# A change to a kernel

A Trainium2 kernel in Tile. Each change is traced through the code before it is run; then its result is given, and at the end why.

## The inputs

From the reference program:

~~~python
D_MODEL = 2048
BATCH = 1
SEQ = 256
DEPTH = 1
DIL_PAIRS = ((128, 1), (512, 4), (2048, 16))
N_GROUPS = len(DIL_PAIRS)
A_HEADS = 8
A_HEAD_DIM = 128
A_WIDTH = A_HEADS * A_HEAD_DIM
A_SPAN = 128
A_BLOCK = 128
G_HEADS = 4
G_DK = D_MODEL // 2
G_DV = D_MODEL
G_HK = G_DK // G_HEADS
G_HV = G_DV // G_HEADS
G_RANK = 16
G_TAU = 16.0
G_CHUNK = 64
N_BUCKETS = 32
MAX_DIST = 2048
D_FF = 5632
CONV_W = 3
LN_EPS = 1e-5
ALPHA = (2 * DEPTH) ** 0.25
BETA = (8 * DEPTH) ** -0.25
IN_SIZES = (A_WIDTH,) * (3 * N_GROUPS) + (G_DK, G_DK, G_DV, G_DV, G_RANK, D_MODEL, D_MODEL)
IN_COLS = sum(IN_SIZES)
kernel_name = 'hybrid_dilated_gla_convffn'
_drawn_inputs = setup_inputs
def setup_inputs(seed: int = 0) -> dict:
    key = jax.random.key(seed)
    ks = jax.random.split(key, 20)
    def nrm(k, shape, scale):
        return jax.random.normal(k, shape, jnp.float32) * scale
    L = DEPTH
    return {
        'x': nrm(ks[0], (BATCH, SEQ, D_MODEL), 1.0),
        'w_in': nrm(ks[1], (L, D_MODEL, IN_COLS), D_MODEL ** -0.5),
        'gla_gate_w': nrm(ks[2], (L, G_RANK, G_DK), G_RANK ** -0.5),
        'gla_gate_b': nrm(ks[3], (L, G_DK), 0.1),
        'gla_norm_g': 1.0 + nrm(ks[4], (L, G_HV), 0.02),
        'w_proj_a': nrm(ks[5], (L, A_WIDTH, D_MODEL), A_WIDTH ** -0.5),
        'w_proj_b': nrm(ks[6], (L, G_DV, D_MODEL), G_DV ** -0.5),
        'w_out': nrm(ks[7], (L, D_MODEL, D_MODEL), BETA * D_MODEL ** -0.5),
        'rel_bias': nrm(ks[8], (N_BUCKETS, N_GROUPS * A_HEADS), 0.5),
        'ln1_g': 1.0 + nrm(ks[9], (L, D_MODEL), 0.02),
        'ln1_b': nrm(ks[10], (L, D_MODEL), 0.02),
        'ffn_w_gate': nrm(ks[11], (L, D_MODEL, D_FF), D_MODEL ** -0.5),
        'ffn_w_up': nrm(ks[12], (L, D_MODEL, D_FF), D_MODEL ** -0.5),
        'ffn_conv_w': nrm(ks[13], (L, CONV_W, D_FF), CONV_W ** -0.5),
        'ffn_conv_b': nrm(ks[14], (L, D_FF), 0.02),
        'ffn_w_down': nrm(ks[15], (L, D_FF, D_MODEL), BETA * D_FF ** -0.5),
        'ln2_g': 1.0 + nrm(ks[16], (L, D_MODEL), 0.02),
        'ln2_b': nrm(ks[17], (L, D_MODEL), 0.02),
    }
def setup_inputs(seed=0):
    import zlib
    import numpy as np
    out = dict(_drawn_inputs(seed))
    spreads = {}
    factors = {'gla_gate_w': 3.372,
     'gla_gate_b': 8.0,
     'gla_norm_g': 23.999,
     'ln1_g': 2.671,
     'ln1_b': 2.724,
     'ffn_conv_b': 8.0,
     'ln2_g': 8.409,
     'ln2_b': 8.202,
     'rel_bias': 3.457}
    for name, (base, spread) in spreads.items():
        noise = np.random.default_rng([zlib.crc32(name.encode()), seed]).standard_normal(out[name].shape)
        drawn = base * np.exp(spread * noise) if base else spread * noise
        out[name] = __import__('jax').numpy.asarray(drawn.astype(out[name].dtype))
    for name, factor in factors.items():
        out[name] = (out[name] * factor).astype(out[name].dtype)
    return out
~~~

## The kernel

This version passes the check below.

~~~python
import math
from contextlib import ExitStack
import numpy as np
import concourse.bass as bass
import concourse.tile as tile
from concourse import mybir
from concourse._compat import with_exitstack
from concourse.masks import make_identity
F32 = mybir.dt.float32
F32R = mybir.dt.float32r
AF = mybir.ActivationFunctionType
ALU = mybir.AluOpType
AX = mybir.AxisListType
P = 128
S = 256
D = 2048
NH = 8
HD = 128
GH = 4
DFF = 5632
NF = DFF // P
RANK = 16
CH = 64
DILS = (1, 4, 16)
SPAN = 128
NBUCKET = 32
MAXDIST = 2048
EPS = 1e-5
ALPHA = 2.0 ** 0.25
TAU = 16.0
NEG = -1e30
FSPLIT = (20, 20, 4)
C_GQ = 9216
C_GK = C_GQ + 1024
C_GV = C_GK + 1024
C_GR = C_GV + 2048
C_GL = C_GR + 2048
C_MA = C_GL + RANK
C_MB = C_MA + D
P_GB = 0
P_NG = 8
P_L1G = 12
P_L1B = 28
P_CW = 44
P_CB = P_CW + 3 * NF
NPAR = P_CB + NF
@with_exitstack
def hybrid_layer(ctx: ExitStack, tc: tile.TileContext, wp, xt, wgl, gw, par, relb, onehot, ln2, out):
    nc = tc.nc
    cpool = ctx.enter_context(tc.tile_pool(name="cpool", bufs=1))
    wpool = ctx.enter_context(tc.tile_pool(name="wpool", bufs=2))
    bpool = ctx.enter_context(tc.tile_pool(name="bpool", bufs=1))
    tpool = ctx.enter_context(tc.tile_pool(name="tpool", bufs=2))
    psm = ctx.enter_context(tc.tile_pool(name="psm", bufs=4, space=bass.MemoryType.PSUM))
    psx = ctx.enter_context(tc.tile_pool(name="psx", bufs=4, space=bass.MemoryType.PSUM))
    dpool = ctx.enter_context(tc.tile_pool(name="dpool", bufs=1, space=bass.MemoryType.DRAM))
    ACT_LN_EXP = "natural_log_exp_and_others"
    def act_set(name, after):
        with tc.issue_after(after.ins):
            nc.scalar.preload_act_table_set(name)
    loaded = nc.scalar.preload_act_table_set(ACT_LN_EXP)
    n_blk = [0]
    def blk(name, dt=F32):
        n_blk[0] += 1
        return bpool.tile([P, 512], dt, tag="blk", name=f"{name}_{n_blk[0]}", bufs=NBLK)
    def tmp(name, dt=F32):
        n_blk[0] += 1
        return tpool.tile([P, S], dt, tag="tmp", name=f"{name}_{n_blk[0]}", bufs=NTMP)
    def big(name, shape, dt=F32):
        n_blk[0] += 1
        return tpool.tile([P, *shape], dt, tag="big", name=f"{name}_{n_blk[0]}", bufs=7)
    def few(name, n, bufs=4):
        n_blk[0] += 1
        return tpool.tile([P, n], F32, tag=name, name=f"{name}_{n_blk[0]}", bufs=bufs)
    def bank(name):
        n_blk[0] += 1
        return psx.tile([P, 512], F32, tag="psx", name=f"{name}_{n_blk[0]}")
    def mbank(name):
        n_blk[0] += 1
        return psm.tile([P, 512], F32, tag="psm", name=f"{name}_{n_blk[0]}")
    one = cpool.tile([P, 1], F32, name="one")
    nc.vector.memset(one, 1.0)
    eps = cpool.tile([P, 1], F32, name="eps")
    nc.gpsimd.memset(eps, EPS)
    n_piece = [0]
    def split(hi, lo, src, engine=nc.vector):
        nc.scalar.activation(hi, src, AF.Copy)
        engine.tensor_tensor(lo, src, hi.bitcast(F32), op=ALU.subtract)
    def piece_in_blocks(i, on_pool=None):
        ws = []
        if on_pool is not None:
            raws = wpool.tile([P, 2048], F32, tag="raw", name=f"raw_{i}", bufs=3)
            nc.sync.dma_start(raws, wp[i])
        for c in range(4):
            cols = slice(c * 512, (c + 1) * 512)
            if on_pool is None:
                raw = blk("braw")
                nc.sync.dma_start(raw, wp[i, :, cols])
            else:
                raw = raws[:, cols]
            ws.append((blk("bhi", F32R), blk("blo", F32R)))
            split(*ws[-1], raw, nc.gpsimd if c in (on_pool or ()) else nc.vector)
        return ws
    def piece(before=(None,)):
        i = n_piece[0]
        n_piece[0] += 1
        raw = wpool.tile([P, 2048], F32, tag="raw", name=f"raw_{i}", bufs=3)
        hi = wpool.tile([P, 2048], F32R, tag="whi", name=f"whi_{i}")
        lo = wpool.tile([P, 2048], F32R, tag="wlo", name=f"wlo_{i}")
        n = 2048 // len(before)
        for k, f in enumerate(before):
            if f is not None:
                f()
            c = slice(k * n, (k + 1) * n)
            nc.sync.dma_start(raw[:, c], wp[i, :, c])
            split(hi[:, c], lo[:, c], raw[:, c])
        return hi, lo
    side = []
    def pump(n=1):
        for _ in range(n):
            if side:
                side.pop(0)()
    def drain():
        while side:
            side.pop(0)()
    def xtiles(name):
        return [bpool.tile([P, 4, 512], F32R, tag="xhl", name=f"{name}_{j}", bufs=4) for j in range(4)]
    X = xtiles("x")
    def load_x(j):
        def f():
            xr = blk("xraw")
            nc.sync.dma_start(xr, xt[:, j * 512 : (j + 1) * 512])
            k = slice(2 * (j % 2), 2 * (j % 2) + 2)
            xv = xr.rearrange("p (k t) -> p k t", k=2)
            split(X[j // 2][:, k, :S], X[j // 2][:, k, S:], xv)
        return f
    def xkc(xs, kc):
        return xs[kc // 4][:, kc % 4, :]
    def b_tile(name, parts, opnd, nk):
        ps = mbank(name)
        for kc in range(nk):
            hi, lo = parts(kc)
            xo = opnd(kc)
            nc.tensor.matmul(ps, hi, xo, start=(kc == 0), stop=False)
            nc.tensor.matmul(ps[:, S:], lo, xo[:, :S], start=False, stop=(kc == nk - 1))
        return ps
    def b16(name, opnd, cuts=1):
        hi, lo = piece((None,) * cuts)
        sl = lambda kc: (hi[:, kc * P : (kc + 1) * P], lo[:, kc * P : (kc + 1) * P])
        return b_tile(name, sl, opnd, 16)
    def b16_three(names, opnd, second):
        by_cols = lambda hi, lo: lambda kc: [a[:, kc * P : (kc + 1) * P] for a in (hi, lo)]
        ws = [by_cols(*piece((None,) * 4))]
        by_blk = lambda b: lambda kc: [a[:, (kc % 4) * P : (kc % 4 + 1) * P] for a in b[kc // 4]]
        ws.append(by_blk(second))
        ws.append(by_blk(piece_in_blocks(n_piece[0] + 1, (0, 1))))
        n_piece[0] += 2
        pss = [mbank(n) for n in names]
        for kc in range(16):
            xo = opnd(kc)
            for w, ps in zip(ws, pss):
                h, l = w(kc)
                nc.tensor.matmul(ps, h, xo, start=(kc == 0), stop=False)
                nc.tensor.matmul(ps[:, S:], l, xo[:, :S], start=False, stop=(kc == 15))
        return pss
    def halves(a):
        return a.rearrange("p (a c) -> p a c", a=2)
    def evacuate(name, pss, parts=False):
        out = []
        for ps in pss:
            if parts:
                two = blk(name, F32R), blk(name, F32R)
                split(*two, ps)
                out.append(two)
            else:
                out.append(blk(name))
                nc.scalar.activation(out[-1], ps, AF.Copy)
        return out
    def b_sum(ps, dst):
        a = tmp("pa")
        nc.scalar.activation(a, ps[:, :S], AF.Copy)
        nc.vector.tensor_tensor(dst, ps[:, S:], a, op=ALU.add)
    def a_part(ps, xo, hi, lo, t, first, last):
        xh = xo[:, t * P : (t + 1) * P]
        xl = xo[:, S + t * P : S + (t + 1) * P]
        nc.tensor.matmul(ps, xh, hi, start=first, stop=False)
        nc.tensor.matmul(ps, xh, lo, start=False, stop=False)
        nc.tensor.matmul(ps, xl, hi, start=False, stop=last)
    def a_chunk(name, opnd, nk, first=None, n_pump=1):
        pss = [mbank(f"{name}_t{t}") for t in range(2)]
        for k0 in range(0, nk, 4):
            hi, lo = piece(first(k0 // 4)) if first else piece()
            for k in range(4):
                kc = k0 + k
                w = slice(k * 512, (k + 1) * 512)
                for t in range(2):
                    a_part(pss[t], opnd(kc), hi[:, w], lo[:, w], t, kc == 0, kc == nk - 1)
            pump(n_pump)
        return pss
    def a_pair_by_half(name, opnd, second):
        hi, lo = piece()
        n_piece[0] += 1
        cols = [slice(k * 512, (k + 1) * 512) for k in range(4)]
        pcs = [[(hi[:, c], lo[:, c]) for c in cols], second]
        pss = [[mbank(f"{name}_t{t}") for t in range(2)] for _ in pcs]
        for t in range(2):
            for ws, ps in zip(pcs, pss):
                for k in range(4):
                    a_part(ps[t], opnd(k), *ws[k], t, k == 0, k == 3)
        return pss
    xop = lambda kc: xkc(X, kc)
    ident = cpool.tile([P, P], F32, name="ident")
    make_identity(nc, ident)
    prm = cpool.tile([P, NPAR], F32, name="prm")
    nc.gpsimd.dma_start(prm, par)
    pc = lambda c: prm[:, c : c + 1]
    ones = cpool.tile([P, P], F32, name="ones")
    nc.gpsimd.memset(ones, 1.0)
    rmask = cpool.tile([P, 512], F32, name="rmask")
    nc.gpsimd.memset(rmask, 1.0)
    nc.gpsimd.memset(rmask.rearrange("p (c t) -> p c t", t=CH)[:, :, 0:1], 0.0)
    gbufs = []
    for i in range(3):
        g = cpool.tile([P, S + 2], F32, name=f"gbuf{i}")
        nc.gpsimd.memset(g[:, 0:2], 0.0)
        gbufs.append(g)
    bvs = dpool.tile([NH, 3, 384], F32, name="bvs")
    bvd = dpool.tile([NH, 3, 32, 384], F32, name="bvd")
    rb = cpool.tile([NBUCKET + 1, 24], F32, name="rb")
    nc.sync.dma_start(rb, relb)
    def distances(g):
        o = blk("oh")[: NBUCKET + 1, :384]
        nc.sync.dma_start(o, onehot[:, g * 384 : (g + 1) * 384])
        def f():
            pb = bank("pbias")
            nc.tensor.matmul(pb[:NH, :384], rb[:, g * NH : (g + 1) * NH], o, start=True, stop=True)
            bv = blk("bv")
            nc.vector.tensor_copy(bv[:NH, :384], pb[:NH, :384])
            nc.sync.dma_start(bvs[:, g], bv[:NH, :384])
        return f
    def copies():
        nc.sync.dma_start(bvd, bvs[:, :, None, :].to_broadcast([NH, 3, 32, 384]))
    side.extend([lambda: None] * 4 + [distances(g) for g in range(3)] + [copies])
    scale = HD ** -0.5
    YA = [None] * NH
    def attend(h, qk, vs, hp, hv):
        st = {}
        def bias():
            T = big("bias", (3, S))
            r = bvd[h]
            for q in range(0, P, 32):
                src = bass.AP(r.tensor, r.offset + 127 - q, [[383, 32], [32 * 384, 3], [1, S]])
                nc.gpsimd.dma_start(T[q : q + 32], src)
            st["T"] = T
        def scores(g):
            def f():
                if not g:
                    st["s"] = blk("s0")[:, :384], big("s1", (768,))
                q, k = (x[hp] for x in qk[g])
                for t in range(2):
                    n = (t + 1) * P
                    ps = bank("ps")
                    nc.tensor.matmul(ps[:, : 2 * n], q[:, t * P : (t + 1) * P], halves(k)[:, :, :n], start=True, stop=False)
                    nc.tensor.matmul(ps[:, n : 2 * n], q[:, S + t * P : S + (t + 1) * P], k[:, :n], start=False, stop=True)
                    s = st["s"][t][:, g * n : (g + 1) * n]
                    for part, rest in ((ps[:, n : 2 * n], st["T"][:, g, S - n :]), (ps[:, :n], s)):
                        nc.vector.scalar_tensor_tensor(s, part, scale, rest, op0=ALU.mult, op1=ALU.add)
            return f
        def soft(t):
            def f():
                s = st["s"][t]
                nm = few("nm", 1)
                nc.vector.tensor_reduce(nm, s, axis=AX.X, op=ALU.max, negate=True)
                l = few("l", 1)
                nc.scalar.activation(s, s, AF.Exp, bias=nm, accum_out=l)
                rl = few("rl", 1)
                nc.vector.reciprocal(rl, l)
                nc.vector.tensor_scalar_mul(s, s, rl)
            return f
        def turn(g):
            def f():
                pt = bank("ppt")
                s0, s1 = st["s"]
                nc.tensor.transpose(pt[:, 0:P], s0[:, g * P : (g + 1) * P], ident)
                for kt in range(2):
                    c = g * S + kt * P
                    nc.tensor.transpose(pt[:, (kt + 1) * P : (kt + 2) * P], s1[:, c : c + P], ident)
                p = big("pT", (2, 384), F32R)
                split(p[:, 0], p[:, 1], pt[:, :384])
                st["p", g] = p
            return f
        def mix(g):
            def f():
                if not g:
                    st["po"] = bank("po")
                po, p = st["po"], st["p", g]
                v0, v1 = ([a[:, hv * P : (hv + 1) * P] for a in vs[g][t]] for t in range(2))
                nc.tensor.matmul(po, v0[0], p[:, :, :S], start=(g == 0), stop=False)
                nc.tensor.matmul(po[:, S:], v0[1], p[:, 0, :S], start=False, stop=False)
                nc.tensor.matmul(halves(po)[:, :, P:], v1[0], p[:, :, S:], start=False, stop=False)
                nc.tensor.matmul(po[:, S + P :], v1[1], p[:, 0, S:], start=False, stop=(g == 2))
                if g == 2:
                    f32 = tmp("yaf")
                    b_sum(po, f32)
                    y = blk("ya", F32R)
                    split(y[:, :S], y[:, S:], f32)
                    YA[h] = y
            return f
        return bias, [scores(g) for g in range(3)], [soft(0), soft(1), turn(0), turn(1), mix(0), turn(2), mix(1), mix(2)]
    def both(a, b):
        for x, y in zip(a, b):
            side.extend([x, y])
    for half in range(2):
        vs = []
        for g in range(3):
            starts = None
            if half == 0 and g == 0:
                starts = lambda j: [load_x(2 * j), None, load_x(2 * j + 1), None]
            with tc.issue_after(loaded.ins):
                pss = a_chunk("v", xop, 16, starts, n_pump=1 + half)
            vs.append(evacuate("v", pss, parts=True))
        for pr in range(2):
            qk = []
            st = [attend(4 * half + 2 * pr + j, qk, vs, j, 2 * pr + j) for j in range(2)]
            for g in range(3):
                two = []
                for which in range(2):
                    hl = []
                    for j in range(2):
                        ps = b16("qk", xop)
                        f = tmp("qkf")
                        b_sum(ps, f)
                        hl.append(blk("qk", F32R))
                        split(hl[j][:, :S], hl[j][:, S:], f)
                        pump()
                    two.append(hl)
                qk.append(two)
                if not g:
                    both(st[0][:1], st[1][:1])
                both(st[0][1][g : g + 1], st[1][1][g : g + 1])
            both(st[0][2], st[1][2])
    GK, GQ, GV = [], [], []
    for dst in (GK, GQ):
        for h in range(GH):
            b = blk("gqk")
            for j in range(2):
                ps = b16("gqk", xop)
                b_sum(ps, b[:, j * S : (j + 1) * S])
                pump(2)
            dst.append(b)
    drain()
    glr = tmp("glr")
    nc.gpsimd.dma_start(glr, wgl)
    glh = tmp("glh", F32R)
    gll = tmp("gll", F32R)
    split(glh, gll, glr)
    places = [slice(r, r + RANK) for r in (0, 32, 64)]
    stack = slice(0, 64 + RANK)
    gws = []
    for j in range(2):
        w = blk("gws")
        nc.gpsimd.memset(w[stack], 0.0)
        for r in places:
            nc.gpsimd.dma_start(w[r], gw[:, j * 512 : (j + 1) * 512])
        gws.append(blk("gwp", F32R))
        nc.scalar.activation(gws[j][stack], w[stack], AF.Copy)
        r = places[1]
        nc.vector.tensor_tensor(gws[j][r], w[r], gws[j][r].bitcast(F32), op=ALU.subtract)
    gl = tmp("gl")
    nc.gpsimd.memset(gl[stack], 0.0)
    pg = bank("pgl")
    for kc in range(16):
        w = slice(kc * RANK, (kc + 1) * RANK)
        xo = xop(kc)
        nc.tensor.matmul(pg[:RANK], glh[:, w], xo, start=(kc == 0), stop=False)
        nc.tensor.matmul(pg[:RANK, S:], gll[:, w], xo[:, :S], start=False, stop=(kc == 15))
    nc.scalar.activation(gl[:RANK], pg[:RANK, :S], AF.Copy)
    nc.vector.tensor_tensor(gl[:RANK], pg[:RANK, S:], gl[:RANK], op=ALU.add)
    for r in places[1:]:
        nc.sync.dma_start(gl[r], gl[:RANK])
    glp = tmp("glp", F32R)
    nc.scalar.activation(glp[stack], gl[stack], AF.Copy)
    r = places[2]
    nc.vector.tensor_tensor(glp[r], gl[r], glp[r].bitcast(F32), op=ALU.subtract)
    O = [None] * 8
    def gla(h):
        st = {}
        def gate():
            pz = bank("pz")
            z = blk("gz")
            for j in range(2):
                dt = 2 * h + j
                c = slice(j * S, (j + 1) * S)
                nc.tensor.matmul(pz[:, c], gws[h // 2][stack, (dt % 4) * P : (dt % 4 + 1) * P], glp[stack], start=True, stop=True)
                nc.scalar.activation(z[:, c], pz[:, c], AF.Identity, bias=pc(P_GB + dt))
            a = blk("ga")
            nc.scalar.activation(a, z, AF.Abs)
            nc.scalar.activation(a, a, AF.Exp, scale=-1.0)
            nc.scalar.activation(a, a, AF.Ln, bias=one)
            nc.vector.scalar_tensor_tensor(z, z, 0.0, a, op0=ALU.min, op1=ALU.subtract)
            c = blk("gc")
            nc.vector.tensor_tensor_scan(c, rmask, z, 0.0, op0=ALU.mult, op1=ALU.add)
            st["c"] = c
        def decay():
            c = st["c"]
            e1 = blk("ge1")
            nc.scalar.activation(e1, c, AF.Exp, scale=1.0 / TAU)
            e2 = blk("ga")
            nc.scalar.activation(e2, c, AF.Exp, scale=-1.0 / TAU)
            c4 = c.rearrange("p (n t) -> p n t", t=CH)
            d = blk("gz")
            d4 = d.rearrange("p (n t) -> p n t", t=CH)
            last = c4[:, :, CH - 1 : CH].to_broadcast([P, 8, CH])
            nc.vector.tensor_tensor(d4, last, c4, op=ALU.subtract)
            nc.scalar.activation(d, d, AF.Exp, scale=1.0 / TAU)
            st["e1"], st["e2"], st["e3"] = e1, e2, d
        def keys():
            q, k = GQ[h], GK[h]
            e1, e2, e3 = st["e1"], st["e2"], st["e3"]
            nc.vector.scalar_tensor_tensor(q, q, 256.0 ** -0.5, e1, op0=ALU.mult, op1=ALU.mult)
            xk = [big("xk", (2, 3, 2, CH)) for _ in range(2)]
            grp = lambda g: xk[g // 3][:, :, g % 3]
            v = lambda a: a.rearrange("p (j n t) -> p j n t", j=2, t=CH)
            k4, i4, n4, e14 = v(k), v(e2), v(e3), v(e1)
            tt = lambda o, a, b: nc.vector.tensor_tensor(o, a, b, op=ALU.mult)
            tt(grp(0), k4[:, :, 0:2], i4[:, :, 0:2])
            tt(grp(3), k4[:, :, 2:4], i4[:, :, 2:4])
            nc.scalar.activation(grp(1)[:, :, 1], grp(0)[:, :, 1], AF.Copy)
            nc.scalar.activation(grp(4)[:, :, 1], grp(3)[:, :, 1], AF.Copy)
            tt(grp(1)[:, :, 0], k4[:, :, 0], n4[:, :, 0])
            tt(grp(2)[:, :, 1], k4[:, :, 1], n4[:, :, 1])
            tt(grp(4)[:, :, 0], k4[:, :, 2], n4[:, :, 2])
            l1 = e14[:, :, 1, CH - 1 : CH].to_broadcast([P, 2, CH])
            l2 = e14[:, :, 2, CH - 1 : CH].to_broadcast([P, 2, CH])
            tt(grp(2)[:, :, 0], grp(1)[:, :, 0], l1)
            qx = tmp("qx")
            q4, qx4 = v(q), qx.rearrange("p (j n t) -> p j n t", j=2, t=CH)
            nc.scalar.activation(qx4[:, :, 0], q4[:, :, 2], AF.Copy)
            tt(qx4[:, :, 1], q4[:, :, 3], l2)
            st["qx"] = qx
            st["xk"] = xk
        def att():
            xk, q, qx = st["xk"], GQ[h], st["qx"]
            pa = bank("patt")
            for grp, c, n, col in ((0, 0, 1, 0), (1, 1, 1, 64), (2, 2, 2, 128), (3, 2, 1, 256), (4, 3, 1, 320)):
                for j in range(2):
                    x = qx[:, j * P : (j + 1) * P] if n == 2 else q[:, j * S + c * CH : j * S + (c + 1) * CH]
                    nc.tensor.matmul(
                        pa[:, col : col + n * CH],
                        xk[grp // 3][:, j, grp % 3].rearrange("p a t -> p (a t)"),
                        x, start=(j == 0), stop=(j == 1),
                    )
            a = blk("att")
            nc.scalar.activation(a[:, :384], pa[:, :384], AF.Copy)
            av = a.rearrange("p (b c) -> p b c", b=2)[:, :, :P]
            nc.gpsimd.affine_select(
                av, av, [[0, 2], [1, P]], ALU.is_ge, 0.0, base=0, channel_multiplier=-1
            )
            st["a"] = a
        def outs():
            a = st["a"]
            pos, sqs = [], []
            for pr in range(2):
                po = bank("pgo")
                for j in range(2):
                    e = slice((2 * pr + j) * P, (2 * pr + j + 1) * P)
                    nc.tensor.matmul(po[:, j * S : (j + 1) * S], GV[h][0][:, e], a[:, :S], start=True, stop=False)
                    nc.tensor.matmul(po[:, j * S + P : (j + 1) * S], GV[h][1][:, e], a[:, S:384], start=False, stop=True)
                sq = blk("sq")
                nc.scalar.activation(sq, po, AF.Square)
                pos.append(po)
                sqs.append(sq)
            nc.vector.tensor_tensor(sqs[0], sqs[0], sqs[1], op=ALU.add)
            ss = tmp("pa")
            nc.vector.tensor_tensor(ss, sqs[0][:, :S], sqs[0][:, S:], op=ALU.add)
            pn = bank("pn")
            nc.tensor.matmul(pn[:, :S], ones, ss, start=True, stop=True)
            rs = tmp("rs")
            nc.scalar.activation(rs, pn[:, :S], AF.Ln, scale=1.0 / 512, bias=eps)
            nc.scalar.activation(rs, rs, AF.Exp, scale=-0.5)
            rb2 = rs[:, None, :].to_broadcast([P, 2, S])
            for pr in range(2):
                o = blk("o")
                nc.vector.tensor_tensor(
                    o.rearrange("p (j t) -> p j t", j=2), pos[pr].rearrange("p (j t) -> p j t", j=2), rb2, op=ALU.mult
                )
                O[2 * h + pr] = o
        return [gate, decay, keys, att], outs
    for h in range(GH):
        stages, o = gla(h)
        side.extend(stages)
        GV.append(evacuate("gv", a_chunk("gv", xop, 16, n_pump=2)))
        side.append(o)
    drain()
    YP = []
    yop = lambda kc: YA[kc]
    for i in range(8):
        hi, lo = piece()
        b = blk("yp")
        for j in range(2):
            sl = lambda kc, j=j: (
                hi[:, kc * S + j * P : kc * S + (j + 1) * P],
                lo[:, kc * S + j * P : kc * S + (j + 1) * P],
            )
            ps = b_tile("yp", sl, yop, 8)
            b_sum(ps, b[:, j * S : (j + 1) * S])
        YP.append(b)
    OB = []
    for e in range(16):
        ps = b16("gr", xop)
        g = tmp("gr")
        b_sum(ps, g)
        sg = tmp("sg")
        nc.scalar.activation(sg, g, AF.Sigmoid)
        nc.vector.scalar_tensor_tensor(sg, sg, pc(P_NG + e % 4), g, op0=ALU.mult, op1=ALU.mult)
        j = slice((e % 2) * S, (e % 2 + 1) * S)
        nc.vector.tensor_tensor(sg, sg, O[e // 2][:, j], op=ALU.mult)
        o = blk("ob", F32R)
        split(o[:, :S], o[:, S:], sg)
        OB.append(o)
    YH = []
    oop = lambda kc: OB[kc]
    for d in range(16):
        j = slice((d % 2) * S, (d % 2 + 1) * S)
        y = tmp("y")
        for br in range(2):
            ps = b16("m", xop)
            m = tmp("gr")
            b_sum(ps, m)
            sg = tmp("sg")
            gated = nc.scalar.activation(sg, m, AF.Sigmoid)
            if br == 0:
                nc.vector.tensor_tensor(y, sg, YP[d // 2][:, j], op=ALU.mult)
            else:
                pb = b16("pb", oop)
                yb = tmp("yb")
                b_sum(pb, yb)
                nc.vector.tensor_tensor(yb, yb, sg, op=ALU.mult)
                nc.vector.tensor_tensor(y, y, yb, op=ALU.add)
        o = blk("yh", F32R)
        split(o[:, :S], o[:, S:], y)
        YH.append(o)
    act_set(ACT_LN_EXP, gated)
    R = []
    s1 = blk("s12")
    cen = tmp("cen")
    hop = lambda kc: YH[kc]
    r_of = lambda d: R[d // 2][:, (d % 2) * S : (d % 2 + 1) * S]
    def residual(d):
        if d % 2 == 0:
            R.append(blk("r"))
        xo = xop(d)
        r = r_of(d)
        nc.gpsimd.tensor_tensor(r, xo[:, :S].bitcast(F32), xo[:, S:].bitcast(F32), op=ALU.add)
        if d:
            nc.vector.scalar_tensor_tensor(r, r, ALPHA, cen, op0=ALU.mult, op1=ALU.subtract)
    for d in range(16):
        if d == 8:
            up0 = piece_in_blocks(n_piece[0] + 9)
        if d == 0:
            residual(0)
        r = r_of(d)
        ps = b16("wo", hop, 4 if d == 15 else 1)
        if d == 0:
            nc.vector.scalar_tensor_tensor(r, r, ALPHA, ps[:, :S], op0=ALU.mult, op1=ALU.add)
            nc.vector.tensor_tensor(r, r, ps[:, S:], op=ALU.add)
            pm = bank("pcen")
            nc.tensor.matmul(pm[:, :S], ones, r, start=True, stop=True)
            nc.scalar.activation(cen, pm[:, :S], AF.Copy, scale=1.0 / P)
            nc.vector.tensor_tensor(r, r, cen, op=ALU.subtract)
            nc.vector.tensor_copy(s1[:, :S], r)
            nc.scalar.activation(s1[:, S:], r, AF.Square)
            residual(1)
            residual(2)
            continue
        if d < 14:
            residual(d + 2)
        nc.vector.tensor_tensor(r, r, ps[:, :S], op=ALU.add)
        nc.vector.tensor_tensor(r, r, ps[:, S:], op=ALU.add)
        sq = tmp("sg")
        nc.scalar.activation(sq, r, AF.Square)
        if d < 15:
            nc.gpsimd.tensor_tensor(s1[:, :S], s1[:, :S], r, op=ALU.add)
            nc.gpsimd.tensor_tensor(s1[:, S:], s1[:, S:], sq, op=ALU.add)
    pn = [bank("pln") for _ in range(2)]
    for p, c in zip(pn, (0, S)):
        nc.tensor.matmul(p[:, :S], ones, s1[:, c : c + S], start=True, stop=False)
    nc.tensor.matmul(pn[0][:, :S], ones, r, start=False, stop=True)
    summed = nc.tensor.matmul(pn[1][:, :S], ones, sq, start=False, stop=True)
    m2 = tmp("m2")
    nc.scalar.activation(m2, pn[0][:, :S], AF.Square, scale=1.0 / D)
    mu = tmp("mu")
    nc.scalar.activation(mu, pn[0][:, :S], AF.Copy, scale=1.0 / D)
    nc.vector.scalar_tensor_tensor(m2, pn[1][:, :S], 1.0 / D, m2, op0=ALU.mult, op1=ALU.subtract)
    nc.scalar.activation(m2, m2, AF.Ln, bias=eps)
    nc.scalar.activation(m2, m2, AF.Exp, scale=-0.5)
    keep = bank("keep")
    with tc.issue_after(summed.ins):
        for _ in range(4):
            nc.tensor.matmul(keep, ones, s1, start=True, stop=True)
    X1 = xtiles("x1")
    for d in range(16):
        (nc.vector if d < 4 else nc.gpsimd).tensor_tensor(r_of(d), r_of(d), mu, op=ALU.subtract)
    for d in range(16):
        r, hi, lo = r_of(d), X1[d // 4][:, d % 4, :S], X1[d // 4][:, d % 4, S:]
        b = pc(P_L1B + d)
        nc.vector.scalar_tensor_tensor(r, r, pc(P_L1G + d), m2, op0=ALU.mult, op1=ALU.mult)
        main = nc.scalar.activation(hi, r, AF.Identity, bias=b)
        if d == 11:
            held = main
        nc.vector.scalar_tensor_tensor(lo, r, b, hi.bitcast(F32), op0=ALU.add, op1=ALU.subtract)
    for d in range(16):
        nc.scalar.activation(r_of(d), r_of(d), AF.Identity, bias=pc(P_L1B + d))
    ACC = [[blk("acc") for _ in range(4)] for _ in range(2)]
    def back(n, t):
        def f():
            pt = bank("pback")
            for j in range(4):
                d = 4 * n + j
                src = R[d // 2][:, (d % 2) * S + t * P : (d % 2) * S + (t + 1) * P]
                nc.tensor.transpose(pt[:, j * P : (j + 1) * P], src, ident)
            nc.scalar.activation(ACC[t][n], pt, AF.Copy, scale=ALPHA)
        return f
    side.extend(back(n, t) for n in range(4) for t in range(2))
    G2, B2 = [], []
    f0 = 0
    x1op = lambda kc: xkc(X1, kc)
    stats = [tpool.tile([P, 4, 6], F32, tag=f"st{t}", name=f"st{t}", bufs=1) for t in range(2)]
    for part, nf in enumerate(FSPLIT):
        last = part == len(FSPLIT) - 1
        H = []
        if last:
            for which, dst in ((0, G2), (1, B2)):
                for n in range(4):
                    b = blk("ln2")
                    src = ln2[which : which + 1, n * 512 : (n + 1) * 512].to_broadcast([P, 512])
                    nc.gpsimd.dma_start(b, src)
                    dst.append(b)
            last_piece = piece_in_blocks(n_piece[0] + 2 * nf + 3)
        for f in range(f0, f0 + nf):
            if f == 0:
                early = dict(zip("gun", b16_three(("fg", "fu", "fg"), x1op, up0)))
            ps = early["g"] if f == 0 else early["n"] if f == 1 else b16("fg", x1op)
            g = gbufs[f % 3]
            b_sum(ps, g[:, 2:])
            c = tmp("gr")
            w = lambda i: pc(P_CW + i * NF + f)
            nc.scalar.activation(c, g[:, 0:S], AF.Identity, scale=w(0), bias=pc(P_CB + f))
            nc.vector.scalar_tensor_tensor(c, g[:, 1 : S + 1], w(1), c, op0=ALU.mult, op1=ALU.add)
            nc.vector.scalar_tensor_tensor(c, g[:, 2 : S + 2], w(2), c, op0=ALU.mult, op1=ALU.add)
            sg = tmp("sg")
            gated = nc.scalar.activation(sg, c, AF.Silu)
            if f == 1:
                with tc.issue_after(held.ins):
                    ps = b16("fu", x1op, 1)
            else:
                ps = early["u"] if f == 0 else b16("fu", x1op)
            u = tmp("yb")
            b_sum(ps, u)
            nc.vector.tensor_tensor(u, u, sg, op=ALU.mult)
            hb = blk("h", F32R)
            split(hb[:, :S], hb[:, S:], u)
            H.append(hb)
            pump()
        drain()
        hk = lambda kc: H[kc]
        for n in range(0, 4, 2):
            if last and n == 2:
                two = a_pair_by_half("wd", hk, last_piece)
            else:
                two = [a_chunk("wd", hk, nf) for _ in range(2)]
            for t in range(2):
                for i in range(2):
                    a = ACC[t][n + i]
                    nc.vector.tensor_tensor(a, a, two[i][t], op=ALU.add)
                    if last:
                        nc.vector.bn_stats(stats[t][:, n + i, :], a)
        f0 += nf
    act_set(ACT_LN_EXP, gated)
    norm = []
    for t in range(2):
        mv = few("mv", 2, 2)
        nc.vector.bn_aggr(mv, stats[t].rearrange("p a b -> p (a b)"))
        rs = few("rs1", 1, 2)
        nc.scalar.activation(rs, mv[:, 1:2], AF.Ln, bias=eps)
        nc.scalar.activation(rs, rs, AF.Exp, scale=-0.5)
        ms = few("ms", 1, 2)
        nc.vector.scalar_tensor_tensor(ms, mv[:, 0:1], -1.0, rs, op0=ALU.mult, op1=ALU.mult)
        norm.append((mv[:, 0:1], rs, ms))
    for t in range(2):
        mean, rs, ms = norm[t]
        for n in range(4):
            a = ACC[t][n]
            o = out[t * P : (t + 1) * P, n * 512 : (n + 1) * 512]
            if n == 0:
                nc.scalar.activation(a, a, AF.Identity, scale=rs, bias=ms)
                nc.gpsimd.tensor_tensor(a, a, G2[n], op=ALU.mult)
                nc.gpsimd.tensor_tensor(a, a, B2[n], op=ALU.add)
            else:
                nc.vector.scalar_tensor_tensor(a, a, mean, G2[n], op0=ALU.subtract, op1=ALU.mult)
                nc.vector.scalar_tensor_tensor(a, a, rs, B2[n], op0=ALU.mult, op1=ALU.add)
            (nc.scalar if (t, n) == (1, 0) else nc.sync).dma_start(o, a)
NBLK = 38
NTMP = 14
def _by_rows(w, c, n):
    k = w.shape[0] // P
    return w[:, c : c + n].reshape(k, P, n).transpose(1, 0, 2).reshape(P, k * n)
def _pieces(w_in, w_proj_a, w_proj_b, w_out, gate, up, down):
    out = []
    b = lambda w, c: out.append(_by_rows(w, c, P))
    def a(w, c):
        for k in range(0, w.shape[0], 512):
            out.append(_by_rows(w[k : k + 512], c, 512))
    for half in range(2):
        for g in range(3):
            a(w_in, g * 3072 + 2048 + half * 512)
        for pr in range(2):
            for g in range(3):
                for which in range(2):
                    for j in range(2):
                        b(w_in, g * 3072 + which * 1024 + (4 * half + 2 * pr + j) * P)
    for c in (C_GK, C_GQ):
        for i in range(8):
            b(w_in, c + i * P)
    for h in range(GH):
        a(w_in, C_GV + h * 512)
    for i in range(8):
        out.append(_by_rows(w_proj_a, i * S, S))
    for i in range(16):
        b(w_in, C_GR + i * P)
    for d in range(16):
        b(w_in, C_MA + d * P)
        b(w_in, C_MB + d * P)
        b(w_proj_b, d * P)
    for d in range(16):
        b(w_out, d * P)
    f0 = 0
    for nf in FSPLIT:
        for f in range(f0, f0 + nf):
            b(gate, f * P)
            b(up, f * P)
        for n in range(4):
            a(down[f0 * P : (f0 + nf) * P], n * 512)
        f0 += nf
    return np.stack(out)
def _bucket_rows():
    out = np.zeros((NBUCKET + 1, 3, 384), np.float32)
    dist = np.arange(SPAN + 1, dtype=np.int64)
    half = NBUCKET // 2
    for g, dil in enumerate(DILS):
        d = dil * dist
        big = half + (
            np.log(np.maximum(d, 1).astype(np.float32) / np.float32(half))
            / np.float32(math.log(MAXDIST / half)) * np.float32(NBUCKET - half)
        ).astype(np.int32)
        bucket = np.where(d < half, d, np.minimum(big, NBUCKET - 1))
        out[NBUCKET, g] = NEG
        for off in range(SPAN + 1):
            j = 255 - dil * off
            if j >= 0:
                out[bucket[off], g, j] = 1.0
                out[NBUCKET, g, j] = 0.0
    return out.reshape(NBUCKET + 1, 3 * 384)
def _columns(v):
    return v.reshape(-1, P).T
def _layout(i):
    f = lambda k: np.asarray(i[k])
    w_in = f("w_in")[0]
    cw = f("ffn_conv_w")[0]
    par = np.concatenate(
        [_columns(f("gla_gate_b")[0]), _columns(f("gla_norm_g")[0]), _columns(f("ln1_g")[0]), _columns(f("ln1_b")[0])]
        + [_columns(cw[k]) for k in range(3)] + [_columns(f("ffn_conv_b")[0])],
        axis=1,
    )
    return {
        "wp": _pieces(
            w_in, f("w_proj_a")[0], f("w_proj_b")[0], f("w_out")[0],
            f("ffn_w_gate")[0], f("ffn_w_up")[0], f("ffn_w_down")[0],
        ),
        "xt": f("x")[0].T.reshape(16, P, S).transpose(1, 0, 2).reshape(P, 16 * S),
        "wgl": _by_rows(w_in, C_GL, RANK),
        "gw": f("gla_gate_w")[0],
        "par": par,
        "relb": np.concatenate([f("rel_bias"), np.ones((1, 24), np.float32)]),
        "onehot": _bucket_rows(),
        "ln2": np.stack([f("ln2_g")[0], f("ln2_b")[0]]),
    }
def kernel(**inputs):
    import concourse.bacc as bacc
    from concourse.bass_utils import run_bass_kernel_spmd
    nc = bacc.Bacc("TRN2", target_bir_lowering=False, num_devices=1)
    arrays, args = {}, []
    for name, a in _layout(inputs).items():
        a = np.ascontiguousarray(a)
        arrays[f"in_{name}"] = a
        args.append(nc.dram_tensor(f"in_{name}", a.shape, mybir.dt.from_np(a.dtype), kind="ExternalInput").ap())
    out = nc.dram_tensor("out_0", (S, D), F32, kind="ExternalOutput").ap()
    with tile.TileContext(nc) as tc:
        hybrid_layer(tc, *args, out)
    r = run_bass_kernel_spmd(nc, [arrays], core_ids=[0])
    return np.asarray(r.results[0]["out_0"]).reshape(1, S, D)
~~~

## The check

Each version is built for the chip and then run in the instruction-level simulator with its race detector on. The run must end, and the outputs must be finite and agree with the reference within bounds. A version can fail by a data race, a semaphore race, a deadlock, NaN or inf, wrong values, a read of memory that it has not written, or a refusal by the build. The simulator fills memory that was never written with NaN and refuses most reads of bytes that still belong to an earlier tile. Tile gives a tile its slot at its first write; tiles of one tag take their slots in the order in which the code first writes them, while other ready work may be reordered; a deadlock over slots is found when the kernel is built. The race detector takes semaphore waits and drains, with what follows from them, as order. Queue order serves between TensorE's matmuls and transposes, except in the row-tile case below; on another engine it does not order a compute instruction's write after an earlier compute instruction's read, whatever the distance. It also counts as data races, when nothing orders them, two engines on one PSUM bank and 32-partition quadrant, reads included; two matmuls from different row tiles of one tiling mode into one bank and quadrant; and two Pool instructions in which different Q7 cores both read or both write the same 16 partitions, the cores being counted from each operand's start partition. A wait on an engine's compute instruction covers its earlier compute instructions. Most reads of SBUF or PSUM bytes last written under another tensor's name are refused, padding included.

## Change 1, to the kernel above

~~~diff
--- before.py
+++ after.py
@@ -89,7 +89,7 @@
     def piece_in_blocks(i, on_pool=None):
         ws = []
         if on_pool is not None:
-            raws = wpool.tile([P, 2048], F32, tag="raw", name=f"raw_{i}", bufs=3)
+            raws = wpool.tile([P, 2048], F32, tag="raw", name=f"raw_{i}", bufs=4)
             nc.sync.dma_start(raws, wp[i])
         for c in range(4):
             cols = slice(c * 512, (c + 1) * 512)
@@ -104,9 +104,15 @@
     def piece(before=(None,)):
         i = n_piece[0]
         n_piece[0] += 1
-        raw = wpool.tile([P, 2048], F32, tag="raw", name=f"raw_{i}", bufs=3)
-        hi = wpool.tile([P, 2048], F32R, tag="whi", name=f"whi_{i}")
-        lo = wpool.tile([P, 2048], F32R, tag="wlo", name=f"wlo_{i}")
+        raw = wpool.tile([P, 2048], F32, tag="raw", name=f"raw_{i}", bufs=4)
+        hi = wpool.tile([P, 2048], F32R, tag="whi", name=f"whi_{i}", bufs=3)
+        lo = wpool.tile([P, 2048], F32R, tag="wlo", name=f"wlo_{i}", bufs=3)
+        if len(before) == 1 and i % 3 == 0:
+            nc.sync.dma_start(raw, wp[i])
+            nc.scalar.activation(hi, raw, AF.Copy)
+            nc.scalar.activation(lo, hi.bitcast(F32), AF.Copy, scale=-1.0)
+            nc.gpsimd.dma_start(lo.bitcast(F32), raw, accum_op=ALU.add)
+            return hi, lo
         n = 2048 // len(before)
         for k, f in enumerate(before):
             if f is not None:
@@ -163,18 +169,11 @@
                 nc.tensor.matmul(ps, h, xo, start=(kc == 0), stop=False)
                 nc.tensor.matmul(ps[:, S:], l, xo[:, :S], start=False, stop=(kc == 15))
         return pss
-    def halves(a):
-        return a.rearrange("p (a c) -> p a c", a=2)
-    def evacuate(name, pss, parts=False):
+    def evacuate(name, pss):
         out = []
         for ps in pss:
-            if parts:
-                two = blk(name, F32R), blk(name, F32R)
-                split(*two, ps)
-                out.append(two)
-            else:
-                out.append(blk(name))
-                nc.scalar.activation(out[-1], ps, AF.Copy)
+            out.append(blk(name))
+            nc.scalar.activation(out[-1], ps, AF.Copy)
         return out
     def b_sum(ps, dst):
         a = tmp("pa")
@@ -256,15 +255,14 @@
             def f():
                 if not g:
                     st["s"] = blk("s0")[:, :384], big("s1", (768,))
-                q, k = (x[hp] for x in qk[g])
+                q, k = qk[g][hp][:, :S], qk[g][hp][:, S:]
+                ps = bank("ps")
                 for t in range(2):
                     n = (t + 1) * P
-                    ps = bank("ps")
-                    nc.tensor.matmul(ps[:, : 2 * n], q[:, t * P : (t + 1) * P], halves(k)[:, :, :n], start=True, stop=False)
-                    nc.tensor.matmul(ps[:, n : 2 * n], q[:, S + t * P : S + (t + 1) * P], k[:, :n], start=False, stop=True)
+                    pt = ps[:, t * P : t * P + n]
+                    nc.tensor.matmul(pt, q[:, t * P : (t + 1) * P], k[:, :n], start=True, stop=True)
                     s = st["s"][t][:, g * n : (g + 1) * n]
-                    for part, rest in ((ps[:, n : 2 * n], st["T"][:, g, S - n :]), (ps[:, :n], s)):
-                        nc.vector.scalar_tensor_tensor(s, part, scale, rest, op0=ALU.mult, op1=ALU.add)
+                    nc.vector.scalar_tensor_tensor(s, pt, scale, st["T"][:, g, S - n :], op0=ALU.mult, op1=ALU.add)
             return f
         def soft(t):
             def f():
@@ -285,25 +283,21 @@
                 for kt in range(2):
                     c = g * S + kt * P
                     nc.tensor.transpose(pt[:, (kt + 1) * P : (kt + 2) * P], s1[:, c : c + P], ident)
-                p = big("pT", (2, 384), F32R)
-                split(p[:, 0], p[:, 1], pt[:, :384])
+                p = blk("pT")[:, :384]
+                nc.scalar.activation(p, pt[:, :384], AF.Copy)
                 st["p", g] = p
             return f
         def mix(g):
             def f():
                 if not g:
-                    st["po"] = bank("po")
+                    st["po"] = bank("po")[:, :S]
                 po, p = st["po"], st["p", g]
-                v0, v1 = ([a[:, hv * P : (hv + 1) * P] for a in vs[g][t]] for t in range(2))
-                nc.tensor.matmul(po, v0[0], p[:, :, :S], start=(g == 0), stop=False)
-                nc.tensor.matmul(po[:, S:], v0[1], p[:, 0, :S], start=False, stop=False)
-                nc.tensor.matmul(halves(po)[:, :, P:], v1[0], p[:, :, S:], start=False, stop=False)
-                nc.tensor.matmul(po[:, S + P :], v1[1], p[:, 0, S:], start=False, stop=(g == 2))
+                v0, v1 = (vs[g][t][:, hv * P : (hv + 1) * P] for t in range(2))
+                nc.tensor.matmul(po, v0, p[:, :S], start=(g == 0), stop=False)
+                nc.tensor.matmul(po[:, P:], v1, p[:, S:], start=False, stop=(g == 2))
                 if g == 2:
-                    f32 = tmp("yaf")
-                    b_sum(po, f32)
                     y = blk("ya", F32R)
-                    split(y[:, :S], y[:, S:], f32)
+                    split(y[:, :S], y[:, S:], po)
                     YA[h] = y
             return f
         return bias, [scores(g) for g in range(3)], [soft(0), soft(1), turn(0), turn(1), mix(0), turn(2), mix(1), mix(2)]
@@ -318,22 +312,17 @@
                 starts = lambda j: [load_x(2 * j), None, load_x(2 * j + 1), None]
             with tc.issue_after(loaded.ins):
                 pss = a_chunk("v", xop, 16, starts, n_pump=1 + half)
-            vs.append(evacuate("v", pss, parts=True))
+            vs.append(evacuate("v", pss))
         for pr in range(2):
             qk = []
             st = [attend(4 * half + 2 * pr + j, qk, vs, j, 2 * pr + j) for j in range(2)]
             for g in range(3):
-                two = []
+                two = [blk("qk") for _ in range(2)]
                 for which in range(2):
-                    hl = []
                     for j in range(2):
                         ps = b16("qk", xop)
-                        f = tmp("qkf")
-                        b_sum(ps, f)
-                        hl.append(blk("qk", F32R))
-                        split(hl[j][:, :S], hl[j][:, S:], f)
+                        b_sum(ps, two[j][:, which * S : (which + 1) * S])
                         pump()
-                    two.append(hl)
                 qk.append(two)
                 if not g:
                     both(st[0][:1], st[1][:1])
@@ -700,7 +689,7 @@
                 nc.vector.scalar_tensor_tensor(a, a, mean, G2[n], op0=ALU.subtract, op1=ALU.mult)
                 nc.vector.scalar_tensor_tensor(a, a, rs, B2[n], op0=ALU.mult, op1=ALU.add)
             (nc.scalar if (t, n) == (1, 0) else nc.sync).dma_start(o, a)
-NBLK = 38
+NBLK = 29
 NTMP = 14
 def _by_rows(w, c, n):
     k = w.shape[0] // P
~~~

### Trace

1. The hunks, in order.
- `piece_in_blocks`: tag `raw` goes from 3 to 4 slots.
- `piece`: `raw` gets 4 slots, `whi` and `wlo` go from 2 (the `wpool` default) to 3. For uncut pieces with `i % 3 == 0`, `lo` is built by a negating ACT copy and an accumulating GpSimd DMA.
- `halves` and the `parts` branch of `evacuate` are removed.
- `scores`: plain F32 matmuls, with both `t` in one `psx` bank.
- `turn`: `pT` moves from tag `big` to `blk`, unsplit.
- `mix`: two F32 matmuls into `bank("po")[:, :S]`, then a split straight from PSUM.
- Main loop: `vs` is unsplit, and q and k share one `blk` per head.
- `NBLK` goes from 38 to 29.

2. Are the names consistent? `halves` was called only in `scores` and `mix`, both rewritten. `evacuate("gv", ...)` passes no `parts`. The three tags get equal `bufs` at each of their call sites. No dangling name remains.

3. Is the new `lo` right? `nc.scalar.activation(lo, hi.bitcast(F32), AF.Copy, scale=-1.0)` writes -hi, exact because hi is already rounded. `nc.gpsimd.dma_start(lo.bitcast(F32), raw, accum_op=ALU.add)` then gives raw - hi. The Trainium skill's DMA page ties accumulation to SWDGE, and this DMA is issued from GpSimd. Both operands are SBUF F32 with one element named once. Tile tracks the write of `lo`, the DMA's access and the matmul's read, so the order comes from semaphores. Whether the builder objects to an F32R matmul operand last written through an F32 view is not visible in these lines.

4. Do the scores stay right? For t=0, n=128 and `pt` is columns 0:128; for t=1, n=256 and `pt` is 128:384. They are disjoint and each is a complete group (`start=True, stop=True`), so the second clear of the written bits harms no open accumulation. VectorE reading 0:128 while TensorE writes 128:384 would be a bank collision, but both belong to one tile and Tile serializes a same-bank pair. `qk[g][hp][:, :S]` is q, since `which=0` is written at columns 0:256; k follows at 256:512. The sum has one PSUM input plus `T` in SBUF.

5. Does `mix` index properly? `pt` holds s0 transposed at 0:128 and s1's two key tiles at 128:256 and 256:384. `p[:, :S]` is key tile 0 against all 256 queries; `p[:, S:]` is key tile 1 against queries 128 to 255, added to `po[:, P:]`, which is columns 128:256 of the sliced tile. `start` falls only at g=0. The final split reads `po` as its one PSUM input. The values are sound.

6. Does SBUF still hold everything? The growth is 8192 each for `raw`, `whi` and `wlo`, 24576 bytes per partition; the saving is 9 × 2048 = 18432. The net is +6144, so the total has to be formed.
- `cpool`: ident 512, ones 512, rmask 2048, prm 220 × 4 = 880 (896 padded), three gbufs of 1032 (1056 padded, 3168), rb 96, one and eps 32 each: about 7296.
- `wpool`: 4 × 8192 + 3 × 8192 + 3 × 8192 = 81920.
- `bpool`: `blk` 29 × 2048 = 59392; `xhl` 4 × 8192 = 32768.
- `tpool`: `tmp` 14 × 1024 = 14336; `big` 7 × 3072 = 21504 (bias, s1 and xk still need 768 floats); nm, l, rl 12 × 32 = 384; mv, rs1, ms 6 × 32 = 192; st0 and st1 192.

Sum: 7296 + 81920 + 59392 + 32768 + 14336 + 21504 + 768 = 217984.

7. Against what limit? The Trainium skill's SBUF page gives 224 KiB active less 16 KiB of descriptor scratch, about 208 KiB or 212992 bytes. The sum is 4992 over. As a check, the passing version is 217984 - 6144 = 211840, which fits with 1152 to spare, less than one further `blk` slot. So `NBLK = 38` was the largest value that fits, which supports the limit. With the new `wpool`, `NBLK` could be at most 26. All pools enter through the same `ExitStack` and live for the whole kernel, so no regions are reused. This is a refusal for space.

8. If space were granted, would 29 slots suffice? In the mixing loop, `OB` holds 16 until d=15, and `YP` and `YH` share the rest. At d=10 the demand is 16 + 3 + 11 = 30. Later gate work needs no `blk` slot and can run ahead to free `YP`, and finally `OB`, so that place can drain.

9. Now the w_out loop at `if d == 8: up0 = piece_in_blocks(...)`. Live then: `YH` 16 (each `b16("wo", hop)` reads all of them through d=15), `s1` 1, `R[0..4]` 5 (d=7 called `residual(9)`), making 22. Each block takes raw, bhi and blo, and keeps two. After c=0, 1, 2 the count is 28. At c=3 the raw takes slot 29 and `bhi` needs a thirtieth.

10. What could release one? The c=3 raw is held until its split, and the `up0` parts until the FFN. `YH` is freed only after d=15's matmuls. `R[5]`, from `residual(10)`, is a later first write of the same tag, so it waits behind `bhi`. The banks of d=10 to 13 are evacuated into `R[5]` and `R[6]`, so they fill all four `psm` slots and d=14 cannot start. The circle closes: a slot deadlock, certain on every schedule.

11. Forecast. Two faults stand, both at build time and neither dependent on schedule: an SBUF total some 5 KB above the usable space, and a `blk` deadlock in the w_out loop. Pool sizes follow from tags and `bufs` alone, so the space refusal is expected to be met before slot scheduling reaches d=8. Which of the two checks the builder makes first is not shown in the printed lines, so the deadlock remains the alternative. The arithmetic of the attention rewrite is expected to be sound.

Verdict before the run: the build refuses it (chance of passing: 3 in 100).

### Result

The version was refused by the build.

~~~text
ValueError: Not enough space for pool "tpool" with 35.75 kb per partition, max_allocated=0 in MemoryType.SB. There was 30.71875 kb per partition left
  Pool allocated at kernel.py:53
  line 788, in kernel: hybrid_layer(tc, *args, out)
~~~

## Trying a fix

Steps 6 and 7 found this fault: the 35.75 kb that `tpool` asks for is their 36608 bytes, and 30.71875 kb remained, a shortfall of 5152. The repair must also cure the `blk` deadlock of steps 9 and 10, so `whi` and `wlo` return to two slots, which pays for 34 `blk` slots.

~~~diff
--- before.py
+++ after.py
@@ -106,6 +106,6 @@
         n_piece[0] += 1
         raw = wpool.tile([P, 2048], F32, tag="raw", name=f"raw_{i}", bufs=4)
-        hi = wpool.tile([P, 2048], F32R, tag="whi", name=f"whi_{i}", bufs=3)
-        lo = wpool.tile([P, 2048], F32R, tag="wlo", name=f"wlo_{i}", bufs=3)
+        hi = wpool.tile([P, 2048], F32R, tag="whi", name=f"whi_{i}")
+        lo = wpool.tile([P, 2048], F32R, tag="wlo", name=f"wlo_{i}")
         if len(before) == 1 and i % 3 == 0:
             nc.sync.dma_start(raw, wp[i])
@@ -690,5 +690,5 @@
                 nc.vector.scalar_tensor_tensor(a, a, rs, B2[n], op0=ALU.mult, op1=ALU.add)
             (nc.scalar if (t, n) == (1, 0) else nc.sync).dma_start(o, a)
-NBLK = 29
+NBLK = 34
 NTMP = 14
 def _by_rows(w, c, n):
~~~

The pools save 16384 bytes and spend 10240, so 37600 bytes remain for the 36608 of `tpool`. The largest `blk` demand is 33, in the w_out loop: 16 `YH`, `s1`, 8 of `R`, 8 of `up0`. The YH loop reaches 32 and attention stays below 30. The remaining risk is what the refusal hid: the accumulating DMA into an F32 view of `lo`, which an F32R matmul then reads without a rounding write. Chance of passing: 58 in 100.

The patched version passed the check.

The build accepts the version, the simulator finds no race and the outputs agree with the reference, so the patch cures the space fault; it was not run on a chip. It adds no order for its own sake, but gives up the third slots of `whi` and `wlo`. `raw` keeps four slots, and the accumulating DMA and the attention rewrite stay. No run tested `NBLK = 34` alone, and the count of 33 was not measured.

## Why change 1 failed

The deciding rule, that every pool must fit the remaining space of a partition, comes from the message; the sizes come from the code. Before the change, 37600 bytes were left for `tpool`, which is 992 spare, and that margin protected its unchanged lines. A second rule governs the cut in `NBLK`: tiles of one tag that are live together need as many slots as there are tiles.

On a chip. The build refuses this version, so no program exists and nothing reaches a chip.

The trace in hindsight. Steps 6 and 7 decided it; the `tpool` part of the sum is exact.

Step 7 is false in "4992 over": the shortfall is 36608 − 31456 = 5152. "with 1152 to spare" is false too: 992 were spare. The 160 bytes lie either in step 6's total for the other pools or in the assumed limit; the message does not say which. The bound of 26 for `NBLK` and the claim that 38 was the largest still hold.

Steps 8 to 10 recount correctly: 30 at d=10, and 22, 28, then a thirtieth slot at c=3. That deadlock was not run, since the space check came first; the patched version has 34 slots and builds. Step 3's doubt about the F32 view is settled for this check: the patched version keeps `lo.bitcast(F32)` as the DMA's destination and passes.

To carry over. When a change trades slot counts between pools, add the bytes per partition of every tag in every pool against the room left, and recount the live tiles of any tag whose slots were cut to pay for it.
